# A change to a kernel

A Trainium2 kernel in raw Bass for eight cores. Each change is traced through the code before it is run; then its result is given, and at the end why.

## The inputs

From the reference program:

~~~python
D_MODEL = 4096
BATCH = 4
SEQ = 2048
DEPTH = 1
MIX_WIDTH = D_MODEL
HEAD_DIM = 128
CONV_WIDTH = MIX_WIDTH // 2
GMLP_WIDTH = MIX_WIDTH - CONV_WIDTH
CONV_GROUPS = CONV_WIDTH // HEAD_DIM
GMLP_HEADS = GMLP_WIDTH // HEAD_DIM
CONV_K = 3
CHUNK = 128
D_FF = 4 * D_MODEL
IN_PROJ_WIDTH = 3 * CONV_WIDTH + 2 * GMLP_WIDTH
EPS = 1e-5
kernel_name = "hybrid_shortconv_gmlp_block"
def setup_inputs(seed: int = 0) -> dict:
    key = jax.random.key(seed)
    ks = jax.random.split(key, 13)
    f32 = jnp.float32
    x = jax.random.normal(ks[0], (BATCH, SEQ, D_MODEL), f32)
    mix_norm_g = 1.0 + 0.02 * jax.random.normal(ks[1], (DEPTH, D_MODEL), f32)
    w_in = jax.random.normal(ks[2], (DEPTH, D_MODEL, IN_PROJ_WIDTH), f32) * D_MODEL ** -0.5
    conv_w = jax.random.normal(ks[3], (DEPTH, CONV_K, CONV_WIDTH), f32) * CONV_K ** -0.5
    spatial_w = jax.random.normal(ks[4], (DEPTH, GMLP_HEADS, CHUNK, CHUNK), f32) * (0.5 * CHUNK ** -0.5)
    spatial_b = 1.0 + 0.02 * jax.random.normal(ks[5], (DEPTH, GMLP_HEADS, CHUNK), f32)
    conv_out_norm_g = 1.0 + 0.02 * jax.random.normal(ks[6], (DEPTH, CONV_WIDTH), f32)
    gmlp_out_norm_g = 1.0 + 0.02 * jax.random.normal(ks[7], (DEPTH, GMLP_WIDTH), f32)
    w_out = jax.random.normal(ks[8], (DEPTH, MIX_WIDTH, D_MODEL), f32) * MIX_WIDTH ** -0.5
    mlp_norm_g = 1.0 + 0.02 * jax.random.normal(ks[9], (DEPTH, D_MODEL), f32)
    w_up = jax.random.normal(ks[10], (DEPTH, D_MODEL, D_FF), f32) * D_MODEL ** -0.5
    w_down = jax.random.normal(ks[11], (DEPTH, D_FF, D_MODEL), f32) * D_FF ** -0.5
    final_norm_g = 1.0 + 0.02 * jax.random.normal(ks[12], (D_MODEL,), f32)
    return {"x": x, "mix_norm_g": mix_norm_g, "w_in": w_in, "conv_w": conv_w,
            "spatial_w": spatial_w, "spatial_b": spatial_b,
            "conv_out_norm_g": conv_out_norm_g, "gmlp_out_norm_g": gmlp_out_norm_g,
            "w_out": w_out, "mlp_norm_g": mlp_norm_g, "w_up": w_up, "w_down": w_down,
            "final_norm_g": final_norm_g}
~~~

## The kernel

This version passes the check below. Parts that the changes do not touch are left out, as marked.

~~~python
import numpy as np
from contextlib import ExitStack
import concourse.bass as bass
import concourse.mybir as mybir
from concourse.bass_utils import run_bass_kernel_spmd
F32 = mybir.dt.float32
BF16 = mybir.dt.bfloat16
AF = mybir.ActivationFunctionType
ALU = mybir.AluOpType
AXX = mybir.AxisListType.X
D = 4096
TOK = 1024
HT = 512
KC = 32
CW = 2048
DFF = 16384
EPS = 1e-5
NP = 16
NRS = 17
PSZ = 7
NPAR = 177
PL = {1: 0, 2: 1, 7: 2, 5: 3, 4: 4, 3: 5, 6: 6}
Q11, Q21, Q12, Q22 = 5, 6, 3, 4
# ... lines 24 to 29 stand in the diff
def visit_list():
    v = []
    std = [(2 * j, 2 * j + 1) for j in range(NP)]
    for hp in range(8):
        v.append(("v", hp, std, CV + 2 * hp, CV + 2 * hp + 1))
        v.append(("u", hp, std, CU + 2 * hp, CU + 2 * hp + 1))
    for j in range(16):
        v.append(("ch", j, std, CC + j, CH + j))
        if j >= NCL and j % 2:
            v.append(("b", j - 1, std, CB + j - 1, CB + j))
    yp = [(16 + 2 * j, 17 + 2 * j) for j in range(8)] + [(2 * j, 2 * j + 1) for j in range(8)]
    for i in range(16):
        v.append(("out", i, yp, 2 * i, 2 * i + 1))
    for f in range(64):
        v.append(("up", f, std, 2 * f, 2 * f + 1))
    for s in range(64):
        ps = [(s + i) % 64 for i in range(NP)]
        n = s % 16
        v.append(("dn", s, [(2 * p, 2 * p + 1) for p in ps], 2 * n, 2 * n + 1))
    return v
WMAT = {"v": "in", "u": "in", "ch": "in", "b": "in", "out": "out", "up": "up", "dn": "dn"}
class Tok:
    __slots__ = ("sem", "val")
    def __init__(self, sem, val):
        self.sem = sem
        self.val = val
class Buf:
    regions = {}
    def __init__(self, name, region=None, lo=0, size=0):
        self.name = name
        self.region = region
        self.lo, self.hi = lo, lo + size
        self.w = None
        self.r = {}
        if region is not None:
            Buf.regions.setdefault(region, []).append(self)
    def over(self):
        if self.region is None:
            return [self]
        return [b for b in Buf.regions[self.region] if b.lo < self.hi and self.lo < b.hi]
# ... lines 70 to 73 left out
class Prog:
    def __init__(self, nc, es):
        Buf.regions = {}
# ... lines 77 to 83 left out
    def wait(self, eng, tok):
# ... lines 85 to 87 left out
        if self.waited.get(key, 0) >= tok.val:
# ... lines 89 to 92 left out
    def deps(self, eng, reads, writes):
# ... lines 94 to 96 left out
        for b in writes:
            for o in b.over():
                if o.w is not None and o.w.sem is not own:
                    self.wait(eng, o.w)
                for t in list(o.r.values()):
                    if t.sem is not own:
                        self.wait(eng, t)
    def commit(self, tok, reads, writes):
        for b in reads:
            old = b.r.get(id(tok.sem))
# ... lines 107 to 111 left out
    def op(self, eng, fn, reads=(), writes=()):
        return self.group(eng, [fn], reads, writes)
    def group(self, eng, fns, reads=(), writes=(), cols=()):
# ... lines 115 to 120 left out
        last = fns[-1]
        self.q[eng].append(lambda e: last(e).then_inc(sem, 1))
# ... lines 123 to 126 left out
    def pe(self, fns, reads=(), writes=()):
        return self.group("pe", fns, reads, writes)
    def act(self, fn, reads=(), writes=(), cols=()):
        return self.group("act", [fn], reads, writes, cols)
    def dve(self, fn, reads=(), writes=()):
        return self.group("dve", [fn], reads, writes)
    def dma(self, eng, dsem, fn, reads=(), writes=()):
        self.deps(eng, reads, writes)
        dsem.val += 16
        sem = dsem.sem
        tok = Tok(sem, dsem.val)
        self.q[eng].append(lambda e: fn(e).then_inc(sem, 16))
        self.commit(tok, reads, writes)
        return tok
def build_nc():
    nc = bass.Bass("TRN2", target_bir_lowering=False)
    dt_in = lambda n, s: nc.dram_tensor(n, s, F32, kind="ExternalInput").ap()
    V = visit_list()
    NV = len(V)
    GRP = [i for i, x in enumerate(V) if x[0] in ("out", "up", "dn") and x[1] == 0]
    assert all(g % 2 == 0 for g in GRP)
# ... lines 148 to 150 left out
    for kind, *_ in V:
        m = WMAT[kind]
        windex.append((m, cnt.get(m, 0)))
        cnt[m] = cnt.get(m, 0) + 1
# ... lines 155 to 159 left out
    ident = dt_in("ident", [128, 128])
    w_cl = dt_in("w_cl", [4, 128, 4096])
# ... lines 162 to 169 left out
    with ExitStack() as es:
        sb = lambda n, s, d: es.enter_context(nc.sbuf_tensor(n, s, d))
        P = Prog(nc, es)
        newsem = lambda n: DmaSem(es.enter_context(nc.semaphore(n)))
# ... lines 174 to 176 left out
        WA = [sb("WA%d" % i, [128, 4096], BF16) for i in range(3)]
        WB = [sb("WB%d" % i, [128, 4096], BF16) for i in range(2)]
        SU = sb("SU", [128, 5 * 1024], F32)
        TT = sb("TT", [128, T_BYTES // 4], F32)
        pcol = sb("pcol", [128, NPAR], F32)
        pst = [es.enter_context(nc.psum_tensor("ps%d" % i, [128, 512], F32)) for i in range(8)]
        B_ps = [Buf("ps%d" % i) for i in range(8)]
        def view(t, reg, name, lo, n, dt=F32):
            sz = n * (4 if dt == F32 else 2)
            ap = t[:, lo // 4:(lo + sz + 3) // 4]
            if dt != F32:
                ap = ap.bitcast(dt)[:, 0:n]
            return ap, Buf(name, reg, lo, sz)
        def tv(name, lo, n, dt=F32):
            assert lo + n * (4 if dt == F32 else 2) <= T_BYTES, name
            return view(TT, "T", name, lo, n, dt)
        def th(name, lo):
            ap, _ = view(TT, "T", name, lo, TOK)
            return ap, [Buf("%s_%d" % (name, h), "T", lo + h * 2048, 2048) for h in range(2)]
        SLOT = PSZ * HT * 2
        R = RR[:].bitcast(BF16).rearrange("p (s c) -> p s c", c=PSZ * HT)
        B_R = [[Buf("R%d_%d" % (s, q), "R", s * SLOT + q * HT * 2, HT * 2) for q in range(PSZ)]
               for s in range(NRS)]
        def plane(s, q, n=1):
            return R[:, s, q * HT:(q + n) * HT]
        RU = RR[:].bitcast(BF16).rearrange("p (u t) -> p u t", t=HT)
        BU = [B_R[u // PSZ][u % PSZ] for u in range(NRS * PSZ)]
        ident_map = [[s * PSZ + q for q in range(PSZ)] for s in range(NRS)]
        cur = {"m": ident_map}
        def remap(old):
            g = [[old[t][PL[p]] for t in range(NP)] for p, _, _ in STEPS]
            qd = [g[0][4 * t:4 * t + 4] for t in range(4)] + [g[1][4 * t:4 * t + 4] for t in range(4)]
            qd += [g[3][9:13], g[3][13:] + g[2][15:]] + [g[4][4 * t:4 * t + 4] for t in range(4)]
            qd += [g[5][0:4], g[5][4:8]]
            sm = [g[2][3 * t:3 * t + 3] for t in range(5)] + [g[3][3 * t:3 * t + 3] for t in range(3)]
            rest = g[5][8:] + g[6]
            sm += [rest[3 * t:3 * t + 3] for t in range(8)]
            m = [sorted(sm[t]) + sorted(qd[t]) for t in range(NP)]
            assert sorted(sum(m, [])) == sorted(sum([old[t] for t in range(NP)], []))
            return m + [ident_map[16]]
        FREED = {0: range(0, 4), 1: range(4, 8), 3: range(8, 10), 4: range(10, 14), 5: range(14, 16)}
        def un(t, q):
            return RU[:, cur["m"][t][q], :]
        def ub(t, q):
            return BU[cur["m"][t][q]]
        def un2(t, q):
            u0, u1 = cur["m"][t][q], cur["m"][t][q + 1]
            return RU[:, u0:u1 + 1:u1 - u0, :]
        SPO = 16 * SLOT
# ... lines 226 to 231 stand in the diff
        s_WB = [newsem("s_WB%d" % i) for i in range(2)]
        su = [view(SU, "SU", "su%d" % i, i * 4096, 2048, BF16) for i in range(5)]
        xst = [view(SU, "SU", "xst%d" % i, i * 4096, TOK) for i in range(5)]
        inv, B_inv = th("inv", 0)
        sqacc, B_sqa = th("sqacc", 4096)
        m1, B_m1 = tv("m1", 8192, HT)
        m4, B_m4 = tv("m4", 10240, HT)
        bst = [tv("bst%d" % i, 12288 + i * 2048, HT) for i in range(8)]
        sqx = [tv("sqx%d" % i, 12288 + i * 4096, TOK) for i in range(4)]
        WmT, B_wm = tv("WmT", 12288, 2048, BF16)
        wm3 = WmT.rearrange("p (h t) -> p h t", t=128)
        biasb = [tv("bias%d" % i, 16384 + i * 512, 128) for i in range(2)]
        gu = [tv("gu%d" % i, 17408 + i * 2048, HT) for i in range(2)]
        tb = [tv("tb%d" % i, 21504 + i * 2048, HT) for i in range(2)]
        sqg = [tv("sqg%d" % i, 25600, HT) for i in range(1)]
        spw_f, B_spwf = tv("spw_f", 17408, 2048)
        gvT = [spv("gvT%d" % i, i * 2048, 1024, BF16) for i in range(2)]
        gvT = [(a.rearrange("p (c e) -> p c e", e=128), b) for a, b in gvT]
        gvc = [spv("gvc%d" % i, 4096 + i * 1024, HT, BF16) for i in range(2)]
        idt, B_idt = spv("idt", 6144, 128, BF16)
        xhs, B_xhs = spv("xhs", 6400, 64)
        sqh, B_sqh = spv("sqh", 6656, 64)
        xhb, B_xhb = spv("xhb", 6912, 64, BF16)
        hs, B_hs = spv("hs", 7040, 32, BF16)
        invh, B_invh = spv("invh", 7104, 2)
        ht, B_ht = spv("ht", 7112, 2)
        invb, B_invb = th("invb", 12288)
        hf, _ = tv("hf", 16384, TOK + 2)
        B_hf = [Buf("hf0", "T", 16392, 2048), Buf("hf1", "T", 16392 + 2048, 2048)]
        B_hfh = Buf("hfh", "T", 16384, 8)
        t1 = []
        a_, _ = tv("t1_0", 20512, TOK)
        t1.append((a_, [Buf("t1_0_%d" % h, "T", 20512 + h * 2048, 2048) for h in range(2)]))
        a_, _ = spv("t1_1", 0, TOK)
        t1.append((a_, [Buf("t1_1_%d" % h, "R", SPO + h * 2048, 2048) for h in range(2)]))
        tmp = [tv("tmp0", 24608, HT)]
        ybf, B_ybf = tv("ybf", 26656, HT)
        ybo = [spv("ybo%d" % i, 4096 + i * 1024, HT, BF16) for i in range(2)]
        yr = [tv("yr%d" % i, 12288 + i * 2048, HT) for i in range(2)] + [spv("yr%d" % i, (i - 2) * 2048, HT)
                                                                        for i in range(2, 5)]
        pr = [th("pr%d" % i, 16384 + i * 4096) for i in range(3)] + [th("pr3", 0)]
        sqo = [tv("sqo%d" % i, 4096 + i * 2048, HT) for i in range(2)]
        sqh2, B_sqh2 = th("sqh2", 12288)
        inv2m, B_inv2m = th("inv2m", 0)
        rr = [tv("rr%d" % i, 4096 + i * 2048, HT) for i in range(2)]
        stg2, B_stg2b = view(TT, "T", "stg2", 16384, PSZ * HT, BF16)
        B_stg2 = [Buf("stg2_%d" % q, "T", 16384 + q * HT * 2, HT * 2) for q in range(PSZ)]
        stg = [(R[:, 16, :], B_R[16]), (stg2, B_stg2)]
        sqf, B_sqf = th("sqf", 0)
        pd = [th("pd%d" % i, 12288 + i * 4096) for i in range(4)]
        invf = [(m1, B_m1), (m4, B_m4)]
        B_const = Buf("const")
        B_hd = [Buf("h_d%d" % i) for i in range(KC)]
        B_yd = [[Buf("y_d%d_%d" % (i, h)) for h in range(2)] for i in range(KC)]
        B_b0 = [[Buf("b0_%d_%d" % (i, h)) for h in range(2)] for i in range(NCL)]
        B_yp = [[Buf("yp%d_%d" % (i, q)) for q in range(4)] for i in range(NP // 2)]
        B_hp = [Buf("hp%d" % i) for i in range(NP)]
        B_ad = [Buf("a_d%d" % i) for i in range(DFF // 256)]
        g1 = pcol[:, 0:32]
        g2 = pcol[:, 32:64]
        gf = pcol[:, 64:96]
        gy = lambda k: pcol[:, 96 + k:97 + k]
        cw = lambda k, j: pcol[:, 128 + k * 16 + j:129 + k * 16 + j]
        ones = pcol[:, 176:177].to_broadcast([128, 128])
        s_x = [newsem("s_x%d" % i) for i in range(5)]
        s_misc = {n: newsem("s_" + n) for n in ("spw", "par", "xh", "idt")}
        s_bias = [newsem("s_bias%d" % i) for i in range(2)]
# ... lines 299 to 304 stand in the diff
        s_yb = newsem("s_yb")
        s_yo = [newsem("s_yo%d" % i) for i in range(2)]
        s_yr = [newsem("s_yr%d" % i) for i in range(5)]
        s_gw = [newsem("s_gw%d" % i) for i in range(2)]
        s_R = [newsem("s_R%d" % i) for i in range(NRS)]
        s_fl = [newsem("s_fl%d" % i) for i in range(56)]
        s_o = [newsem("s_o%d" % i) for i in range(8)]
        deferred = []
        def defer(n, fn):
            deferred.append([n, fn])
        def tick():
            for it in deferred:
                it[0] -= 1
            for it in [i for i in deferred if i[0] <= 0]:
                deferred.remove(it)
                it[1]()
        def flush():
            while deferred:
                tick()
        def tt(eng, o, a, b, op, reads, writes):
            return P.op(eng, lambda e: e.tensor_tensor(out=o, in0=a, in1=b, op=op), reads=reads, writes=writes)
        ADD, SUB, MUL, MAX = ALU.add, ALU.subtract, ALU.mult, ALU.max
        def act(o, i, func, reads, writes, **kw):
            P.act(lambda e: e.activation(out=o, in_=i, func=func, **kw), reads=reads, writes=writes)
        mb = {"n": 0, "one": False}
        def misc_bank():
            i = 7 if mb["one"] else 6 + mb["n"] % 2
            mb["n"] += 1
            return pst[i], B_ps[i]
        def mm1(bnk, lo, n, pairs, reads, bb, first=True, last=True):
            fns = []
            for i, (l, r) in enumerate(pairs):
                fns.append(lambda e, l=l, r=r, i=i: e.matmul(
                    bnk[:, lo:lo + n], lhsT=l, rhs=r, start=first and i == 0,
                    stop=last and i == len(pairs) - 1))
# ... lines 340 to 349 left out
                P.dve(lambda e, s=s: e.reciprocal(out=dst[:, s], in_=dst[:, s]), reads=[bdst[h]], writes=[bdst[h]])
        def zero(ap, bufs):
            P.dve(lambda e: e.memset(ap, 0.0), writes=bufs)
        def sq_add(src, bsrc, tq, dst, bdst, eng="pool"):
            q, bq = tq
            act(q, src, AF.Square, [bsrc], [bq])
            tt(eng, dst, dst, q, ADD, [bq, bdst], [bdst])
        def combos1(pl3, bp):
            a = pl3[:, 5 * HT:7 * HT].rearrange("p (k t) -> p k t", t=HT)
            P.dve(lambda e: e.tensor_tensor(
                out=pl3[:, 0:2 * HT].rearrange("p (k t) -> p k t", t=HT), in0=a,
                in1=pl3[:, 4 * HT:5 * HT].unsqueeze(1).to_broadcast([128, 2, HT]), op=ADD),
                reads=[bp[5], bp[6], bp[4]], writes=[bp[0], bp[1]])
        def combos2(pl3, bp):
            tt("dve", pl3[:, 2 * HT:3 * HT], pl3[:, 4 * HT:5 * HT], pl3[:, 3 * HT:4 * HT], SUB,
               [bp[3], bp[4]], [bp[2]])
            tt("dve", pl3[:, 6 * HT:7 * HT], pl3[:, 6 * HT:7 * HT], pl3[:, 5 * HT:6 * HT], SUB,
               [bp[6], bp[5]], [bp[6]])
            tt("dve", pl3[:, 3 * HT:4 * HT], pl3[:, 3 * HT:4 * HT], pl3[:, 5 * HT:6 * HT], ADD,
               [bp[3], bp[5]], [bp[3]])
        def sums_a(t):
            m = cur["m"][t]
            if max(m[1] - m[0], m[6] - m[5]) > 63:
                for q in range(2):
                    tt("dve", un(t, q), un(t, 5 + q), un(t, 4), ADD, [ub(t, 5 + q), ub(t, 4)], [ub(t, q)])
                tt("dve", un(t, 2), un(t, 4), un(t, 3), SUB, [ub(t, 3), ub(t, 4)], [ub(t, 2)])
                return
            o, a, b = un2(t, 0), un2(t, 5), un(t, 4).unsqueeze(1).to_broadcast([128, 2, HT])
            P.dve(lambda e: e.tensor_tensor(out=o, in0=a, in1=b, op=ADD),
                  reads=[ub(t, 5), ub(t, 6), ub(t, 4)], writes=[ub(t, 0), ub(t, 1)])
            tt("dve", un(t, 2), un(t, 4), un(t, 3), SUB, [ub(t, 3), ub(t, 4)], [ub(t, 2)])
        def sums_b(t):
# ... lines 382 to 388 stand in the diff
            if which == 0:
                s, t, b, sem = v % 3, WA, B_WA, s_WA
            else:
# ... lines 392 to 403 stand in the diff
            h = int(name[1])
            if v in GRP and name[0] == "b":
                return su[2 + h][0][:, 0:n * 128], su[2 + h][1]
            t, b = (WA[v % 3], B_WA[v % 3]) if name[0] == "a" else (WB[v % 2], B_WB[v % 2])
            return t[:, h * n * 128:(h + 1) * n * 128], b
        def gload(v, h):
            m, i = windex[v]
            n = len(V[v][2]) * 128
            a, b = su[2 + h]
            P.dma("pool", s_gw[h], lambda e: e.dma_start(out=a[:, 0:n], in_=w_st[m][i, 1, :, h * n:(h + 1) * n]),
                  writes=[b])
        def wsum(v, i):
            if v >= NV:
                return
            n = len(V[v][2]) * 128
            x, y, sg = SUMS[i]
            (xa, xb), (ya, yb) = piece(v, x), piece(v, y)
            so, sob = piece(v, "s%d" % i)
            tt("dve", so[:, 0:n], xa, ya, ADD if sg > 0 else SUB, [xb, yb], [sob])
        def run_visit(v, slots, cons, gsz=16, halo=None, hook=None):
            n = len(V[v][2])
            bs = 3 * (v % 2)
            bk = [(pst[bs + i], B_ps[bs + i]) for i in range(3)]
            for st, (pr_, bi, src) in enumerate(STEPS):
                wt, bw = piece(v, src)
                bnk, bb = bk[bi]
                first = pr_ in (1, 5, 7, 4)
                last = pr_ in (1, 3, 2, 6)
                q = PL[pr_]
                for g0 in range(0, n, gsz):
                    g1_ = min(n, g0 + gsz)
                    fns = []
                    wr = [bb]
                    rd = [bw] + [ub(slots[j], q) for j in range(g0, g1_)]
                    for j in range(g0, g1_):
                        fns.append(lambda e, j=j, wt=wt, bnk=bnk, rhs=un(slots[j], q), first=first, last=last: e.matmul(
                            bnk[:], lhsT=wt[:, j * 128:(j + 1) * 128], rhs=rhs,
                            start=first and j == 0, stop=last and j == n - 1, skip_group_check=True))
                        if halo is not None and pr_ in halo:
                            hsrc, hb, hfirst, hlast = halo[pr_]
                            fns.append(lambda e, j=j, wt=wt, hsrc=hsrc, hb=hb, hfirst=hfirst, hlast=hlast: e.matmul(
                                pst[hb][:, 0:2], lhsT=wt[:, j * 128:(j + 1) * 128], rhs=hsrc(j),
                                start=hfirst and j == 0, stop=hlast and j == n - 1, skip_group_check=True))
                    if halo is not None and pr_ in halo:
                        wr = wr + [B_ps[halo[pr_][1]]]
                        rd = rd + [B_xhb, B_hs]
                    P.pe(fns, reads=rd, writes=wr)
                cons[st](bnk, bb)
                if hook is not None:
                    hook(st)
                if v + 1 in GRP:
                    if st in (3, 4):
                        gload(v + 1, st - 3)
                elif v + 1 == TAIL:
# ... lines 458 to 464 stand in the diff
                if st == 6 and v + 1 not in GRP:
                    wload(v + 5 if v + 3 in GRP else v + 3, 1)
                tick()
        TAIL_SUM = {0: (TAIL, 2), 2: (TAIL, 3), 3: (TAIL + 1, 2), 4: (TAIL + 1, 3)}
        def run_group(v, order, evac, after, pre):
            mb["one"] = True
            n0, n1 = len(V[v][2]), len(V[v + 1][2])
            jobs = [(0, 11, 0), (0, 12, 1), (0, 21, 2), (0, 22, 3), (1, 11, 4), (1, 12, 5), (1, 21, 6), (1, 22, 7)]
            A = {11: ((5, "a0"), (3, "b0")), 21: ((6, "a0"), (4, "b0")), 12: ((5, "b1"), (3, "a1")),
                 22: ((6, "b1"), (4, "a1"))}
            last = [max(t for t, ja, jb in order if (ja, jb)[w] is not None) for w in range(2)]
            first = [min(t for t, ja, jb in order if (ja, jb)[w] is not None) for w in range(2)]
            def mm(w, d, bi, i, t, j):
                q, nm = A[d][i]
                wt, bw = piece(v + w, nm)
                return (lambda e, a=wt[:, j * 128:(j + 1) * 128], r=un(t, q), b=pst[bi], st=t == first[w] and i == 0,
                        sp=t == last[w] and i == 1: e.matmul(b[:], lhsT=a, rhs=r, start=st, stop=sp,
                                                             skip_group_check=True)), [bw, ub(t, q)]
            for t, *js in order:
                pre(t)
                live = [x for x in jobs[:7] if js[x[0]] is not None]
                if t >= min(last):
                    for w, d, bi in live:
                        ms = [mm(w, d, bi, i, t, js[w]) for i in range(2)]
                        P.pe([m[0] for m in ms], reads=ms[0][1] + ms[1][1], writes=[B_ps[bi]])
                else:
                    ms = []
                    for w in range(2):
                        for ds in ((11, 21), (12, 22)):
                            for i in range(2):
                                ms += [mm(x[0], x[1], x[2], i, t, js[w]) for x in live if x[0] == w and x[1] in ds]
                    P.pe([m[0] for m in ms], reads=sum([m[1] for m in ms], []), writes=[B_ps[x[2]] for x in live])
# ... lines 497 to 500 left out
            for i in (0, 1, 4):
                wsum(v + 2, i)
            for n_, (w, d, bi) in enumerate(jobs):
                evac(w, d, pst[bi], B_ps[bi])
                if n_ == 2:
                    wsum(v + 2, 2)
                    wsum(v + 2, 3)
                    for u in (v + 3, v + 4):
                        wload(u, 0)
                        wload(u, 1)
            for t, *js in order:
                if n0 == len(order) or t > 1:
                    sums_c(t)
            mb["one"] = False
        def base_cons(c11, c12, c21, c22):
            def s0(b, bb):
                act(m1, b[:], AF.Copy, [bb], [B_m1])
            def s1(b, bb):
                tt("dve", m1, m1, b[:], SUB, [bb, B_m1], [B_m1])
            def s3(b, bb):
                tt("dve", m1, b[:], m1, ADD, [bb, B_m1], [B_m1])
                c11(m1, B_m1)
            def s4(b, bb):
                tt("dve", m4, b[:], m1, ADD, [bb, B_m1], [B_m4])
                c12(b[:], bb)
            def s5(b, bb):
                tt("dve", m4, m4, b[:], SUB, [bb, B_m4], [B_m4])
                c21(b[:], bb)
            def s6(b, bb):
                tt("dve", m4, b[:], m4, ADD, [bb, B_m4], [B_m4])
                c22(m4, B_m4)
            return [s0, s1, s1, s3, s4, s5, s6]
        P.dma("act", s_misc["par"], lambda e: e.dma_start(out=pcol[:], in_=par), writes=[B_const])
        B_pcol = B_const
        def xload(k):
            a, b = xst[k % 5]
            P.dma("sp", s_x[k % 5], lambda e: e.dma_start(out=a, in_=xT[k]), writes=[b])
# ... lines 538 to 548 stand in the diff
        for k in range(KC):
            a, b = xst[k % 5]
            s, q = k // 2, xq(k)
            act(plane(s, q, 2), a, AF.Copy, [b, B_const], [B_R[s][q], B_R[s][q + 1]], scale=g1[:, k:k + 1])
            q_, bq = sqx[k % 4]
            if k % 4 == 3:
                tt("dve", q_, a, a, MUL, [b], [bq])
            else:
                act(q_, a, AF.Square, [b], [bq])
            tt("dve", sqacc, sqacc, q_, ADD, [bq] + B_sqa, B_sqa)
# ... lines 559 to 564 stand in the diff
                c0 = (k % 8) * 512 + (i // 2) * 128
                return e.matmul(pst[i][:], lhsT=t[:, c0:c0 + 128], rhs=plane(k // 2, xq(k) + i % 2),
                                start=k == 0, stop=k == KC - 1)
            if not last:
                P.pe([lambda e, i=i, cmm=cmm: cmm(e, i) for i in range(8)],
                     reads=[bt, B_R[s][q], B_R[s][q + 1]], writes=B_ps)
# ... lines 571 to 583 stand in the diff
                    combos2(R[:, s - 1, :], B_R[s - 1])
            if k == 12:
                P.dve(lambda e: e.tensor_tensor(
                    out=xhb.rearrange("p (c h) -> p c h", h=2), in0=xhs.rearrange("p (c h) -> p c h", h=2),
                    in1=g1.unsqueeze(2).to_broadcast([128, 32, 2]), op=MUL),
                    reads=[B_xhs, B_const], writes=[B_xhb])
                xp = xhb.rearrange("p (j r h) -> p j r h", r=2, h=2)
                P.dve(lambda e: e.tensor_tensor(out=hs.rearrange("p (j h) -> p j h", h=2), in0=xp[:, :, 0, :],
# ... lines 592 to 597 stand in the diff
            if n_ % 2 == 0:
                P.dve(lambda e, o=o, i=i: e.tensor_copy(out=o, in_=pst[i][:]), reads=[B_ps[i]], writes=[bo])
            else:
                act(o, pst[i][:], AF.Copy, [B_ps[i]], [bo])
# ... lines 602 to 608 stand in the diff
        wload(2, 1)
        def x_norm():
            rms_row(sqacc, B_sqa, inv, B_inv, D)
            bnk, bb = misc_bank()
            mm1(bnk, 0, 64, [(ones, sqh)], [B_sqh, B_const], bb)
            P.dve(lambda e: e.reduce_sum(out=invh, in_=bnk[:, 0:64].rearrange("p (c h) -> p h c", h=2), axis=AXX),
                  reads=[bb], writes=[B_invh])
            act(invh, invh, AF.Sqrt, [B_invh], [B_invh], scale=1.0 / D, bias=EPS)
            P.dve(lambda e: e.reciprocal(out=invh, in_=invh), reads=[B_invh], writes=[B_invh])
            tt("dve", invh, invh, invh, MUL, [B_invh], [B_invh])
            zero(sqacc, B_sqa)
            P.dma("sp", s_misc["spw"], lambda e: e.dma_start(
                out=spw_f.rearrange("p (h t) -> p h t", t=128), in_=sp_w), writes=[B_spwf])
            P.op("pool", lambda e: e.affine_select(
                out=spw_f.rearrange("p (h t) -> p h t", t=128),
# ... lines 624 to 630 stand in the diff
            if hd < 16:
                P.dma("sp", s_bias[hd % 2], lambda e: e.dma_start(
                    out=biasb[hd % 2][0], in_=sp_b[hd].partition_broadcast(128)), writes=[biasb[hd % 2][1]])
        defer(1, x_norm)
        hsl = lambda h: slice(h * HT, (h + 1) * HT)
        unc = {"n": 0}
        yn = {"n": 0}
        def v_unit(hd, h, src, bsrc):
            g, bg = gu[unc["n"] % 2]
            c, bc = gvc[unc["n"] % 2]
            unc["n"] += 1
            tt("dve", g, src, inv[:, hsl(h)], MUL, [bsrc, B_inv[h]], [bg])
            act(c, g, AF.Gelu_apprx_tanh, [bg], [bc])
            def transp():
                tb_, tbb = misc_bank()
                fns = [lambda e, ck=ck: e.matmul(tb_[:, ck * 128:(ck + 1) * 128], lhsT=c[:, ck * 128:(ck + 1) * 128],
                                                 rhs=idt, start=True, stop=True) for ck in range(4)]
                P.pe(fns, reads=[bc, B_idt], writes=[tbb])
                o, bo = gvT[hd % 2]
                act(o[:, h * 4:h * 4 + 4, :], tb_[:].rearrange("p (c e) -> p c e", e=128), AF.Copy, [tbb], [bo])
            defer(2, transp)
        def u_unit(hd, h, src, bsrc):
            g, bg = gu[unc["n"] % 2]
            t_, bt = tb[unc["n"] % 2]
            unc["n"] += 1
            tt("dve", g, src, inv[:, hsl(h)], MUL, [bsrc, B_inv[h]], [bg])
            act(g, g, AF.Gelu_apprx_tanh, [bg], [bg])
            vt, bvt = gvT[hd % 2]
            bias, bbias = biasb[hd % 2]
            def spat():
                sb_, sbb = misc_bank()
                fns = [lambda e, ck=ck: e.matmul(sb_[:, ck * 128:(ck + 1) * 128], lhsT=vt[:, h * 4 + ck, :],
                                                 rhs=wm3[:, hd, :], start=True, stop=True) for ck in range(4)]
                P.pe(fns, reads=[bvt, B_wm], writes=[sbb])
                P.dve(lambda e: e.tensor_tensor(
                    out=t_.rearrange("p (c t) -> p c t", t=128), in0=sb_[:].rearrange("p (c t) -> p c t", t=128),
                    in1=bias.unsqueeze(1).to_broadcast([128, 4, 128]), op=ADD), reads=[sbb, bbias], writes=[bt])
                tt("dve", t_, t_, g, MUL, [bt, bg], [bt])
                y_out(16 + hd, h, t_, bt, sqg[0])
                if h == 1:
                    bias_load(hd + 2)
            defer(1, spat)
        def y_out(k, h, t_, bt, tq):
            sem = s_ys[yn["n"] % 4]
            yn["n"] += 1
            P.dma("sp", sem, lambda e: e.dma_start(out=y_d[k, :, hsl(h)], in_=t_), reads=[bt], writes=[B_yd[k][h]])
            sq_add(t_, bt, tq, sqacc[:, hsl(h)], B_sqa[h])
# ... lines 678 to 687 left out
        def ch_cons(j):
            t, bt = t1[j % 2 if j >= NCL else 0]
            lo = [hf[:, 2:2 + HT], hf[:, 2 + HT:2 + TOK]]
            def c11(x, bx):
                tt("dve", lo[0], x, inv[:, hsl(0)], MUL, [bx, B_inv[0]], [B_hf[0]])
            def c12(x, bx):
                tt("dve", lo[0], x, lo[0], MUL, [bx, B_hf[0]], [B_hf[0]])
            def c21(x, bx):
                tt("dve", lo[1], x, inv[:, hsl(1)], MUL, [bx, B_inv[1]], [B_hf[1]])
                tt("dve", ht, pst[6][:, 0:2], invh, MUL, [B_ps[6], B_invh], [B_ht])
                tt("dve", hf[:, 0:2], pst[7][:, 0:2], ht, MUL, [B_ps[7], B_ht], [B_hfh])
            def c22(x, bx):
                tt("dve", lo[1], x, lo[1], MUL, [bx, B_hf[1]], [B_hf[1]])
                if j == 0:
                    norm_b()
                P.dve(lambda e: e.tensor_scalar(out=t, in0=hf[:, 0:TOK], scalar1=cw(0, j), scalar2=None, op0=MUL),
                      reads=B_hf + [B_hfh, B_const], writes=bt)
                for k in (1, 2):
                    P.dve(lambda e, k=k: e.scalar_tensor_tensor(
                        out=t, in0=hf[:, k:k + TOK], scalar=cw(k, j), in1=t, op0=MUL, op1=ADD),
                        reads=B_hf + [B_hfh, B_const] + bt, writes=bt)
                if j < NCL:
                    b0, bb0 = t1[1]
                    tt("dve", t, t, b0, MUL, bt + bb0, bt)
                    for h in range(2):
                        y_out(j, h, t[:, hsl(h)], bt[h], tmp_next())
# ... lines 714 to 716 left out
        def b0_load(j):
            a, b = t1[1]
            P.dma("sp", s_b0, lambda e: e.dma_start(out=a, in_=b0_d[j]), reads=B_b0[j], writes=b)
        def b_cons(j):
            def unit(n, h, src, bsrc):
                t, bt = t1[n % 2]
                tt("dve", t[:, hsl(h)], src, t[:, hsl(h)], MUL, [bsrc, bt[h]], [bt[h]])
                y_out(n, h, t[:, hsl(h)], bt[h], tmp_next())
# ... lines 725 to 730 left out
        def yb_load(c):
            if c < 32:
                k, h = 16 + c // 2, c % 2
                P.dma("sp", s_yb, lambda e: e.dma_start(out=ybf, in_=y_d[k, :, hsl(h)]), reads=[B_yd[k][h]],
                      writes=[B_ybf])
        def yb_norm(c):
            if c < 32:
# ... lines 738 to 742 left out
                P.dma("sp", s_yo[c % 2], lambda e: e.dma_start(out=yp_d[p, :, q * HT:(q + 1) * HT], in_=o), reads=[bo],
                      writes=[B_yp[p][q]])
        def yb_hook(c):
            def f(st):
                if st == 2:
                    yb_norm(c)
                    yb_load(c + 1)
                if st == 5:
# ... lines 751 to 764 left out
        def ya_load(c):
            if c < 32:
                k, h = c // 2, c % 2
                a, b = yr[c % 5]
                P.dma("sp", s_yr[c % 5], lambda e: e.dma_start(out=a, in_=y_d[k, :, hsl(h)]), reads=[B_yd[k][h]],
                      writes=[b])
        def ya_norm(c):
# ... lines 772 to 776 left out
            if k % 2:
                tt("pool", a, a, iv, MUL, [b, biv], [b])
                act(o, a, AF.Copy, [b, B_const], [bo], scale=gy(k))
# ... lines 780 to 783 left out
        class Ring:
            def __init__(self, bufs, order, src, bsrc, eng, extra=()):
# ... lines 786 to 789 left out
                self.bufs = list(bufs) + list(extra)
                self.skip = range(nb, nb + ne)
            def load(self):
# ... lines 793 to 798 left out
                P.dma(self.eng, s_pl[self.at(i)], lambda e: e.dma_start(out=a, in_=self.src[k]),
# ... lines 800 to 802 left out
        def h_store(ring, i0, r, k):
            x, bx = ring.tile(i0 + r)
            P.dma("sp", s_ps[ring.at(i0 + r)], lambda e: e.dma_start(out=h_d[k], in_=x), reads=bx, writes=[B_hd[k]])
            if r and i0 not in ring.skip:
                defer(2, lambda: (ring.load(), ring.load()))
# ... lines 808 to 823 left out
        def dn_plain(ring, i0, tiles):
            X = quads(ring, i0)
            def unit(d):
                a, ba = X[d]
                def f(src, bsrc):
                    tt("dve", a, a, src, ADD, [bsrc, ba], [ba])
                    if d == 22:
                        for s_, op in ((11, SUB), (12, SUB), (21, ADD)):
                            tt("dve", a, a, X[s_][0], op, [ba, X[s_][1]], [ba])
# ... lines 833 to 836 left out
        def acc_cons(ring, i0, tiles, done, first, last):
            X = quads(ring, i0)
            def add(eng, d, s_, op):
                (a, ba), (c, bc) = X[d], s_
# ... lines 841 to 853 left out
            def e11():
                done(0, 0, *X[11])
                if last:
                    add("dve", 22, X[11], ADD)
            def e12():
                done(1, 0, *X[12])
                if last:
                    add("dve", 22, X[12], ADD)
            def e21():
                done(0, 1, *X[21])
                if last:
# ... lines 865 to 871 left out
        def out_done(i):
            pl3, bp = stg[0]
            def done(r, h, x, bx):
                q = (Q12 if r else Q11) + h
                act(pl3[:, q * HT:(q + 1) * HT], x, AF.Copy, [bx, B_const], [bp[q]], scale=g2[:, 2 * i + r:2 * i + r + 1])
                sq_add(x, bx, sqo[h], sqh2[:, hsl(h)], B_sqh2[h])
                if r == 1 and h == 1:
                    P.dma("sp", s_st[0], lambda e: e.dma_start(out=hp_d[i], in_=pl3[:, 3 * HT:]), reads=bp[3:],
                          writes=[B_hp[i]])
            return done
        def pair_load(t, src, bsrc, eng="act"):
            us = cur["m"][t][3:]
            runs = []
            for i, u in enumerate(us):
# ... lines 886 to 891 left out
            for i, r in runs:
                step = r[1] - r[0] if len(r) > 1 else 1
                o = RU[:, r[0]:r[-1] + 1:step, :]
                i_ = src[:, i * HT:(i + len(r)) * HT].rearrange("p (u t) -> p u t", t=HT)
                sem.val += 16
                P.q[eng].append(lambda e, o=o, i_=i_: e.dma_start(out=o, in_=i_).then_inc(sem.sem, 16))
# ... lines 898 to 902 left out
        def up_cons(f, plain=False):
# ... lines 904 to 910 left out
            def c22(x, bx):
                unit(1, 1, x, bx)
                P.dma("sp", s_st[f % 2], lambda e: e.dma_start(out=a_d[f], in_=pl3[:, 3 * HT:]), reads=bp[3:],
# ... lines 914 to 930 left out
        def unit_bufs(us):
# ... lines 932 to 941 left out
            return [(RF[:, a:b + 1:b - a, :], [BU[a], BU[b]]) for a, b in near + list(zip(left[::2], left[1::2]))]
        def flat_bufs(ap, reg, n):
            f = ap.bitcast(F32) if ap.dtype != F32 else ap
            return [(f[:, i * HT:(i + 1) * HT].rearrange("p (a t) -> p a t", a=2),
                     [Buf("%s_f%d" % (reg[0], reg[1] + i * 2048), reg[0], reg[1] + i * 2048, 2048)]) for i in range(n)]
# ... lines 947 to 951 left out
        def fin_load(h, k):
            a, b = fb[h][k]
            P.dma("sp", s_fl[h * NF + k], lambda e: e.dma_start(
                out=a, in_=h_d[k, :, hsl(h)].rearrange("p (a t) -> p a t", a=2)), reads=[B_hd[k]], writes=b)
        def tail_hook(st):
            n0 = len(fb[0])
            if st == 2:
                fb[0] += unit_bufs(role((0, 2), range(NRS)))
            elif st == 5:
                j = (TAIL - 1) % 3
                fb[0] += flat_bufs(WA[j][:], ("WA%d" % j, 0), 4)
# ... lines 963 to 970 left out
        def fin_out(h, k):
# ... lines 972 to 981 left out
            P.dma("act", q, lambda e: e.dma_start(out=out[k, :, hsl(h)].rearrange("p (a t) -> p a t", a=2), in_=a),
                  reads=b)
        def run_tail():
# ... lines 985 to 989 left out
            X = [quads(rings["h"], 2 * s_) for s_ in (62, 63)]
            slots = [[(s_ + t) % NRS for t in range(NP)] for s_ in (62, 63)]
            def conv(w):
                a, ba = X[w][22]
                for s_, op in ((11, ADD), (12, ADD), (21, SUB)):
                    tt("dve", a, a, X[w][s_][0], op, [ba, X[w][s_][1]], [ba])
            def prod(w, bi, terms, d, op):
                fns, rd = [], []
                for i, (nm, q) in enumerate(terms):
                    wt, bw = piece(TAIL + w, nm)
                    rd.append(bw)
                    for j in range(NP):
                        fns.append(lambda e, a=wt[:, j * 128:(j + 1) * 128], r=un(slots[w][j], q), b=pst[bi],
                                   st=i == 0 and j == 0, sp=i == len(terms) - 1 and j == NP - 1:
                                   e.matmul(b[:], lhsT=a, rhs=r, start=st, stop=sp, skip_group_check=True))
# ... lines 1005 to 1024 left out
            for w in range(2):
                j = (TAIL + w) % 2
                fb[1] += flat_bufs(WB[j][:, 0:2048], ("WB%d" % j, 0), 2)
                j = (TAIL + w) % 3
                fb[1] += flat_bufs(WA[j][:, 2048:4096], ("WA%d" % j, 4096), 2)
# ... lines 1030 to 1043 left out
            ks = list(range(NF, KC)) + list(range(NF))
# ... lines 1045 to 1065 left out
        idr = list(range(NP))
# ... lines 1067 to 1070 left out
        def handover(load):
            m = remap(cur["m"])
            def f(st):
                old, cur["m"] = cur["m"], m
                for t in FREED.get(st, ()):
# ... lines 1076 to 1079 left out
        def start_group(v, kind):
# ... lines 1081 to 1083 left out
            if kind == "out":
# ... lines 1085 to 1087 left out
                def pre(t):
# ... lines 1089 to 1091 left out
                    if t == 3:
                        norm_a2(0)
                        norm_a2(1)
                        rings["x"] = Ring(pr, list(range(KC)), xT, None, "act")
# ... lines 1096 to 1141 left out
        for v, (kind, i, kp, n1, n2) in enumerate(V):
            if v in GRP:
# ... lines 1144 to 1147 left out
            if v - 1 in GRP or v > TAIL:
# ... lines 1149 to 1152 left out
            gsz = 1 if v - 2 in GRP else 16
# ... lines 1154 to 1183 left out
            if v + 1 in GRP:
# ... lines 1185 to 1190 left out
            if kind == "dn" and i + NRS - 1 < 79:
                if v + 1 == TAIL:
                    defer(6, lambda i=i: tail_sums((i + NRS - 1) % NRS))
                    hook = tail_hook
                else:
                    defer(6, lambda i=i: pair_sums((i + NRS - 1) % NRS))
# ... lines 1197 to 1223 left out
def tile_weights(w_in, w_out, w_up, w_down):
# ... lines 1225 to 1236 left out
    cl = w_in[:, CB * 128:CB * 128 + 512].reshape(4, 8, 128, 512).transpose(0, 2, 1, 3)
    res["w_cl"] = np.ascontiguousarray(cl).reshape(4, 128, 4096)
    return res
def kernel(x, mix_norm_g, w_in, conv_w, spatial_w, spatial_b, conv_out_norm_g, gmlp_out_norm_g,
# ... lines 1241 to 1243 left out
    Bn, S, Dm = x.shape
# ... lines 1245 to 1252 left out
    shared["ident"] = np.eye(128, dtype=np.float32)
# ... lines 1254 to 1266 left out
    res = run_bass_kernel_spmd(nc, in_maps, core_ids=list(range(ncores)))
    outs = [np.asarray(r["out"], dtype=np.float32).reshape(Dm, TOK).T for r in res.results]
    return np.ascontiguousarray(np.concatenate(outs, axis=0)).reshape(Bn, S, Dm)
~~~

## The check

Each version is built for the chip and then run in the instruction-level simulator with its race detector on. The run must end, and the outputs must be finite and agree with the reference within bounds. A version can fail by a data race, a semaphore race, a deadlock, NaN or inf, wrong values, a read of memory that it has not written, or a refusal by the build. The simulator fills memory that was never written with NaN and refuses most reads of bytes that still belong to an earlier tile.

## Change 1, to the kernel above

~~~diff
--- before.py
+++ after.py
@@ -24,6 +24,7 @@
 STEPS = [(1, 0, "s0"), (5, 1, "a1"), (7, 2, "s1"), (4, 0, "s2"), (3, 1, "s3"), (2, 0, "a0"), (6, 2, "s4")]
 SUMS = [("a0", "a1", 1), ("b0", "a1", 1), ("b0", "a0", -1), ("b1", "a1", -1), ("a0", "b1", 1)]
 SUM_AT = {0: (0,), 2: (1,), 3: (2,), 4: (3,), 6: (4,)}
+SUM_FIRST = {4: (2, 3, 4), 5: (0,), 6: (1,)}
 SUM_LATE = {4: (0, 1), 5: (2, 3), 6: (4,)}
 CB, CC, CH, CU, CV = 0, 16, 32, 48, 64
 NCL = 4
@@ -226,6 +227,8 @@
         def spv(name, lo, n, dt=F32):
             assert lo + n * (4 if dt == F32 else 2) <= SLOT, name
             return view(RR, "R", name, SPO + lo, n, dt)
+        def view_of(t, reg, lo, n):
+            return t[:, lo:lo + n], Buf("%s_%d" % (reg, lo), reg, lo * 2, n * 2)
         B_WA = [Buf("WA%d" % i, "WA%d" % i, 0, 8192) for i in range(3)]
         B_WB = [Buf("WB%d" % i, "WB%d" % i, 0, 8192) for i in range(2)]
         s_WA = [newsem("s_WA%d" % i) for i in range(3)]
@@ -299,6 +302,7 @@
         s_ys = [newsem("s_ys%d" % i) for i in range(4)]
         s_b0s = [newsem("s_b0s%d" % i) for i in range(8)]
         s_b0 = newsem("s_b0")
+        s_clq = [newsem("s_clq%d" % i) for i in range(4)]
         s_pl = [newsem("s_pl%d" % i) for i in range(6)]
         s_ps = [newsem("s_ps%d" % i) for i in range(6)]
         s_st = [newsem("s_st%d" % i) for i in range(2)]
@@ -382,7 +386,7 @@
             tt("dve", un(t, 3), un(t, 3), un(t, 5), ADD, [ub(t, 3), ub(t, 5)], [ub(t, 3)])
         def sums_c(t):
             tt("dve", un(t, 6), un(t, 6), un(t, 5), SUB, [ub(t, 6), ub(t, 5)], [ub(t, 6)])
-        def wload(v, which):
+        def wload(v, which, reads=()):
             if v >= NV:
                 return
             m, i = windex[v]
@@ -392,12 +396,14 @@
                 s, t, b, sem = v % 2, WB, B_WB, s_WB
             n = len(V[v][2])
             P.dma("pool", sem[s], lambda e: e.dma_start(out=t[s][:, 0:n * 256], in_=w_st[m][i, which, :, 0:n * 256]),
-                  writes=[b[s]])
+                  reads=list(reads), writes=[b[s]])
         def piece(v, name):
             n = len(V[v][2])
             if v >= TAIL and name[0] == "s":
                 i = int(name[1]) - 2 + 2 * (v - TAIL)
                 return su[i][0], su[i][1]
+            if v == 0 and name[0] == "s":
+                return su[(int(name[1]) + 2) % 5]
             if name[0] == "s":
                 a, b = su[int(name[1])]
                 return a, b
@@ -458,7 +464,7 @@
                     if st in TAIL_SUM:
                         wsum(*TAIL_SUM[st])
                 else:
-                    for i in (SUM_LATE if v - 2 in GRP else SUM_AT).get(st, ()):
+                    for i in (SUM_FIRST if v == 0 else SUM_LATE if v - 2 in GRP else SUM_AT).get(st, ()):
                         wsum(v + 1, i)
                 if st == 5:
                     wload(v + 3, 0)
@@ -538,11 +544,17 @@
         for k in range(5):
             xload(k)
         P.dma("act", s_misc["xh"], lambda e: e.dma_start(out=xhs, in_=xh), writes=[B_xhs])
-        cl = [(WB[0], B_WB[0], s_WB[0]), (WA[0], B_WA[0], s_WA[0]), (WA[1], B_WA[1], s_WA[1]),
+        cl = [(WB[1], B_WB[1], s_WB[1]), (WA[0], B_WA[0], s_WA[0]), (WA[1], B_WA[1], s_WA[1]),
               (WA[2], B_WA[2], s_WA[2])]
-        for i, (t, b, s) in enumerate(cl):
-            P.dma("pool", s, lambda e, t=t, i=i: e.dma_start(out=t[:], in_=w_cl[i]), writes=[b])
-        P.dma("pool", s_misc["idt"], lambda e: e.dma_start(out=idt, in_=ident), writes=[B_idt])
+        clq = [view_of(WB[1], "WB1", q * 1024, 1024) for q in range(4)]
+        def cl_load(i, reads=()):
+            t, b, s = cl[i]
+            P.dma("pool", s, lambda e: e.dma_start(out=t[:], in_=w_cl[i]), reads=list(reads), writes=[b])
+        for q in range(4):
+            a, b = clq[q]
+            P.dma("pool", s_clq[q], lambda e, a=a, q=q: e.dma_start(out=a, in_=w_cl[0, :, q * 1024:(q + 1) * 1024]),
+                  writes=[b])
+        cl_load(1)
         zero(sqacc, B_sqa)
         def xq(k):
             return Q12 if k % 2 else Q11
@@ -559,6 +571,12 @@
             if k + 5 < KC:
                 xload(k + 5)
             t, bt, _ = cl[k // 8]
+            if k < 8:
+                bt = clq[k // 2][1]
+            if k in (3, 9):
+                cl_load(2 + k // 9, [B_R[s][q]])
+            if k == 12:
+                P.dma("pool", s_misc["idt"], lambda e: e.dma_start(out=idt, in_=ident), writes=[B_idt])
             order = [0, 1, 2, 6, 7, 3, 4, 5]
             fns, last = [], k == KC - 1
             def cmm(e, i, k=k, t=t):
@@ -571,13 +589,12 @@
             else:
                 for i in order:
                     P.pe([lambda e, i=i, cmm=cmm: cmm(e, i)], reads=[bt, B_R[s][q], B_R[s][q + 1]], writes=[B_ps[i]])
-            if k == 8:
-                wload(0, 1)
-                wload(1, 1)
-            if k == 16:
-                wload(0, 0)
-            if k == 24:
-                wload(1, 0)
+            if k == 13:
+                wload(0, 1, [B_R[s][q]])
+            if k == 18:
+                wload(0, 0, [B_R[s][q]])
+            if last:
+                wsum(0, 0)
             if k % 2:
                 combos1(R[:, s, :], B_R[s])
                 if s >= 1:
@@ -592,6 +609,8 @@
                                                 in1=xp[:, :, 1, :], op=ADD), reads=[B_xhb], writes=[B_hs])
                 tt("dve", sqh, xhs, xhs, MUL, [B_xhs], [B_sqh])
         combos2(R[:, NP - 1, :], B_R[NP - 1])
+        wload(1, 0)
+        wload(1, 1)
         wload(2, 0)
         for n_, i in enumerate([0, 1, 2, 6, 7, 3, 4, 5]):
             o, bo = bst[n_]
@@ -602,7 +621,7 @@
             P.dma("sp", s_b0s[n_], lambda e, o=o, i=i: e.dma_start(
                 out=b0_d[i // 2, :, (i % 2) * HT:(i % 2 + 1) * HT], in_=o), reads=[bo], writes=[B_b0[i // 2][i % 2]])
             if n_ == 2:
-                for i_ in range(3):
+                for i_ in range(1, 3):
                     wsum(0, i_)
         for i_ in range(3, 5):
             wsum(0, i_)
@@ -624,7 +643,7 @@
                 in_=spw_f.rearrange("p (h t) -> p h t", t=128),
                 pattern=[[0, 16], [1, 128]], compare_op=ALU.is_ge,
                 fill=0.0, base=0, channel_multiplier=-1), reads=[B_spwf], writes=[B_spwf])
-            P.dve(lambda e: e.tensor_copy(out=WmT, in_=spw_f), reads=[B_spwf], writes=[B_wm])
+            act(WmT, spw_f, AF.Copy, [B_spwf], [B_wm])
             for hd in range(2):
                 bias_load(hd)
         def bias_load(hd):
~~~

### Trace

**1. Hunks in order.**
- `SUM_FIRST` is a new table of when visit 1's sums are issued during visit 0.
- `view_of` makes a slice and a Buf in a named region.
- `s_clq` adds four semaphores.
- `wload` takes extra `reads`.
- `piece` rotates visit 0's sum tiles to `su[(i+2)%5]`.
- The schedule lookup in `run_visit` uses `SUM_FIRST` when `v == 0`.
- `cl[0]` moves from WB[0] to WB[1] and is loaded in quarters. `cl_load(1)` follows at once.
- In the k loop, `bt` is a quarter Buf for k < 8. `cl_load(2)` comes at k=3, `cl_load(3)` at k=9 and the `idt` load at k=12.
- `wload(0,1)` comes at k=13, `wload(0,0)` at k=18 and `wsum(0,0)` at k=31.
- `wload(1,0)` and `wload(1,1)` move behind the loop.
- The later `wsum(0, ...)` loop starts at 1.
- `WmT` is written by ScalarE instead of VectorE.

**2. Do the quarters cover what the matmuls read?** `c0 = (k % 8) * 512 + (i // 2) * 128` spans 0..511 at k=0, 512..1023 at k=1 and 3584..4095 at k=7. Quarter `k // 2` holds columns 1024q..1024q+1023, so k=0,1 lie in quarter 0, k=4,5 in quarter 2 (2048..3071) and k=7 in quarter 3. Each DMA has its own semaphore, so a partial count from one cannot stand in for another. At k=8, `bt` returns to B_WA[0], which `cl_load(1)` wrote.

**3. Is the quarter Buf tied to the whole WB[1]?** `view_of` gives region "WB1", lo `q*2048` bytes, size 2048. B_WB[1] is region "WB1", 0..8192. `over()` matches them, so `wload(1, 1)` waits on the four quarter DMAs and on the PE readers of k=0..7. s_WB[1] has its first increment there, and its value starts from zero with that load.

**4. Chunk loads 2 and 3.** `2 + k // 9` is 2 at k=3 and 3 at k=9: WA[1] for k=16..23 and WA[2] for k=24..31. Both are issued before their first reader. `B_R[s][q]` was written by the activation at the top of the same trip, so the Pool queue waits for an earlier ScalarE operation.

**5. Can the pretended reads deadlock?** At k=3 the read is B_R[1][3]. `combos2` for s=1 comes at k=5 and writes plane 3, so VectorE waits for `cl_load(2)`. That DMA waits only for the k=3 activation. At k=9 the plane is B_R[4][3], written at k=11; at k=13 it is B_R[6][3], written at k=15. At k=18 it is B_R[9][5], which neither combo writes. Every wait points to an operation issued earlier in the program, and each queue keeps that order, so no cycle forms.

**6. Could a wait on these shared DMA semaphores be met by another increment?** s_WA[0] takes 16 from `cl_load(1)`, 32 from `wload(0,0)` and 48 from `wload(3,0)`. In `deps`, each later load waits on `o.w`, the previous token of the same buffer. Only one DMA per semaphore is in flight, which is what the Trainium skill's DMA page asks for when it wants one semaphore per in-flight slot.

**7. Visit 0's weights.** `wload(0,1)` writes WB[0], which the chunks no longer use. `wload(0,0)` writes WA[0] at k=18; its last chunk reader is k=15, and B_WA[0] carries that PE token. `wload(1,0)` takes WA[1] after readers up to k=23, and `wload(2,0)` takes WA[2] after k=31. `wload(2,1)` overwrites WB[0] and is issued after `wsum(0,3)` and `wsum(0,4)`, the last readers of b1.

**8. Does the early `wsum(0, 0)` hit a live x tile?** The x tiles share region "SU". k=27,28,29,30,31 use xst 2,3,4,0,1. `piece(0,"s0")` is su[2], bytes 8192..12287, exactly xst2, last used at k=27 and never reloaded because `k + 5 < KC` stops at k=26 (which loads 31). The ScalarE read of it is in B's readers, and VectorE waits for that. s1 and s2 go to su3 and su4, then s3 and s4 to su0 and su1 after the loop. All five sums are still written: 0 in the loop, 1..2 at `n_ == 2`, 3..4 after.

**9. Rotated tiles against visit 1's unrotated ones.** Visit 0 reads su2 at step 0, su3 at step 2, su4 at step 3, su0 at step 4 and su1 at step 6. `SUM_FIRST` writes su2, su3 and su4 after step 4, su0 after step 5 and su1 after step 6. Every write follows the last reader in issue order, and `deps` makes VectorE wait on the PE token. The old `SUM_AT` would have written su0 after step 0, so the table switch is needed and present. Visit 1 then finds all five under `su[int(name[1])]`. Its own step 0 writes su0 for visit 2 after reading it.

**10. Inputs of those sums.** Visit 1's sums read WA[1] and WB[1]. `wload(3,0)` at step 5 goes to WA[0], whose last PE reader is a0 in step 5 itself. `wload(3,1)` at step 6 overwrites WB[1]; `wsum(1,1)`, the last reader of b0, stands before it in the code.

**11. The `idt` move.** Slot 16 bytes 6144..6399 are next to `xhs` at 6400 and do not overlap it. The DMA casts, which the Trainium skill allows only from GpSimd, and this queue is "pool". `transp` reads B_idt in visit 0, later than k=12.

**12. `WmT` on ScalarE.** `tick()` stands inside the step loop, so `x_norm` runs after step 0. The bf16 output at T 12288..16383 overlaps bst0, bst1 and sqx0. Is the change of owner covered? The bst stores are DMA readers and sqx0's readers are VectorE; both are foreign semaphores to ScalarE, so it waits. It reads B_spwf after the Pool select. Later VectorE writes to `gu` at 17408 overlap `spw_f` and now wait on ScalarE's read; `tb`, also written by VectorE, is covered alike. PE reads B_wm with the ScalarE token. Shapes are both [128, 2048] and both operands are in SBUF, legal for ScalarE; rounding to bf16 is the same conversion. The waits again point backward: select, then the spw DMA.

**13. Resources.** The printed semaphores come to 138 with the four new ones. The engine semaphores are in omitted lines. No SBUF is added. The bodies of `commit` and of the read half of `deps` are omitted; they serve unchanged uses of the same kind.

**14. Weighing.** No fault was found. The riskiest new access is visit 1's sums overwriting rotated tiles that visit 0 still multiplies by. It is closed by `SUM_FIRST = {4: (2, 3, 4), 5: (0,), 6: (1,)}` together with `self.wait(eng, t)` over the readers. The partial-region load of WB[1] comes second and is closed by `over()`. The forecast is that the version passes.

Verdict before the run: it passes the check (chance of passing: 92 in 100).

### Result

The version passed the check. It also gave the right result on a Trainium2 chip.

## Why change 1 passed

A near version failed with a data race:

~~~text
RaceCondition: Single-core race (core 0)
READ(TT) without proper synchronization with prior op WRITE(TT) which is DVE instruction #137, but this READ is only synchronized with DVE instructions through #136.
Prior Instruction I-30201 : DVE TensorTensor out=[dt.float32@TT_set+4864:[[7176, 128], [1, 512]]] in=[dt.float32@TT_set+2560:[[7176, 128], [1, 512]], dt.float32@TT_set+512:[[7176, 128], [1, 512]]] op=AluOpType.mult  update:S[c_dve]++1
Current Instruction I-30208 : DVE TensorCopy out=[dt.bfloat16@TT_set+6144:[[14352, 128], [1, 2048]]] in=[dt.float32@TT_set+4352:[[7176, 128], [1, 2048]]]  update:S[c_dve]++1
~~~

From that version to this one:

~~~diff
--- before.py
+++ after.py
@@ -644,5 +644,5 @@
                 pattern=[[0, 16], [1, 128]], compare_op=ALU.is_ge,
                 fill=0.0, base=0, channel_multiplier=-1), reads=[B_spwf], writes=[B_spwf])
-            defer(7, lambda: P.dve(lambda e: e.tensor_copy(out=WmT, in_=spw_f), reads=[B_spwf], writes=[B_wm]))
+            act(WmT, spw_f, AF.Copy, [B_spwf], [B_wm])
             for hd in range(2):
                 bias_load(hd)
~~~

The easiest place to break is `spw_f`, bytes 17408 to 25599 of `TT`, which `gu` and `tb` reuse. `act(WmT, spw_f, AF.Copy, [B_spwf], [B_wm])` is issued inside `x_norm`, at the tick after step 0 of visit 0. The first `v_unit` write to `gu` comes at step 3. The read is therefore earlier in program order, and the write half of `deps` makes VectorE wait for ScalarE's reader token through `over()`.

The near version used `defer(7, ...)`. Added during that tick, it falls due at the tick after step 0 of visit 1. By then the four `v_unit` calls of visit 0 have written both `gu` tiles. I-30201 multiplies `m4` (word 2560) by the second half of `inv` (word 512) into word 4864, byte 19456, which is `gu[1]`. I-30208 then copies 2048 words from 4352, so it takes in `gu[1]` with no wait on instruction #137.

The message gives the missing wait. The code gives the deeper fault: `B_spwf` no longer holds the spatial weights, so a wait alone would not restore them. The Trainium skill also says the VectorE drain does not make a same-engine read after write safe.

The trace in hindsight. The forecast was right. Step 12 decides the place the near version exposes: it puts `x_norm` after step 0 and has `gu` and `tb` writes wait on ScalarE's read. Step 14 ranks the rotated sum tiles as riskier; step 9 closes those correctly. Recounted: the quarters, the x tiles 2, 3, 4, 0, 1 for k=27 to 31, the planes at k=3, 9, 13 and 18, and the 138 printed semaphores all agree. Steps 3, 8, 12 and 13 rest partly on the omitted bodies of `commit` and of the read half of `deps`; the result settles that doubt for this program in the checker, and the separate chip run gave the right result.

To carry over. When a copy out of a reused staging tile is moved or deferred, count the ticks to its real issue point and check that no tile over the same bytes is written before it.
